# A change to a kernel

A Trainium2 kernel in raw Bass. Each change is traced through the code before it is run; then its result is given, and at the end why.

## The inputs

From the reference program:

~~~python
D_MODEL = 1024
BATCH = 1
SEQ = 256
DEPTH = 1
CTX_LEN = 256
GRID_W = 64
D_CONV = 1024
CONV_W = 3
N_Q_HEADS = 8
N_KV_HEADS = 2
HEAD_DIM = 128
GROUP = N_Q_HEADS // N_KV_HEADS
ROPE_THETA = 10000.0
D_FF = 2816
Q_BLOCK = 128
EPS = 1e-6
N_MOD = 9
Q_W = N_Q_HEADS * HEAD_DIM
KV_W = N_KV_HEADS * HEAD_DIM
PIECE_WIDTHS = (D_CONV, D_CONV, D_CONV, Q_W, KV_W, KV_W, 2 * D_MODEL)
D_IN = int(sum(PIECE_WIDTHS))
SPLITS = tuple(int(s) for s in np.cumsum(PIECE_WIDTHS)[:-1])
DEPTH_2 = 2
CHUNK = 64
A_HEADS = 4
A_WIDTH = D_MODEL
A_HEAD_DIM = A_WIDTH // A_HEADS
CONV_WIDTH = 4
B_HEADS = 8
B_WIDTH = D_MODEL
B_HEAD_DIM = B_WIDTH // B_HEADS
SB_BLOCK = 128
POOL_WINDOWS = (2, 4, 8, 16)
C_GROUPS = len(POOL_WINDOWS)
C_WIDTH = 2 * D_MODEL
C_GROUP_DIM = C_WIDTH // C_GROUPS
N_EVEN = (DEPTH_2 + 1) // 2
N_ODD = DEPTH_2 // 2
EVEN_SPLITS = [A_WIDTH] * 5 + [A_HEADS] * 2 + [B_WIDTH] * 4
EVEN_IN = sum(EVEN_SPLITS)
EVEN_OUT = A_WIDTH + B_WIDTH
ODD_IN = 2 * C_WIDTH
def setup_inputs(seed=0):
    out = dict(first_inputs(seed))
    for name, value in second_inputs(seed + 1).items():
        if name != "x":
            out[name + "_2"] = value
    return out
def setup_inputs(seed=0):
    import zlib
    import numpy as np
    out = dict(_drawn_inputs(seed))
    spreads = {}
    factors = {'q_norm_g': 8.0,
     'k_norm_g': 8.0,
     'post_norm_g_2': 2.909,
     'bias_i_2': 64.0,
     'head_norm_g_2': 4.2}
    for name, (base, spread) in spreads.items():
        noise = np.random.default_rng([zlib.crc32(name.encode()), seed]).standard_normal(out[name].shape)
        drawn = base * np.exp(spread * noise) if base else spread * noise
        out[name] = __import__('jax').numpy.asarray(drawn.astype(out[name].dtype))
    for name, factor in factors.items():
        out[name] = (out[name] * factor).astype(out[name].dtype)
    return out
~~~

## The kernel

This version passes the check below. Parts that the changes do not touch are left out, as marked.

~~~python
from contextlib import ExitStack
from dataclasses import dataclass, field
import numpy as np
import concourse.bass as bass
from concourse import mybir
F32 = mybir.dt.float32
F32R = mybir.dt.float32r
ALU = mybir.AluOpType
ACT = mybir.ActivationFunctionType
AX = mybir.AxisListType.X
D = 1024
T = 256
DFF = 2816
EPS = 1e-6
NEG = -1e30
WR = 6
SR = 4
LOOK = 3
NS = 6
LANES = 3
VEC = {}
_at = 0
for _name, _n in (("n1", 8), ("n2", 8), ("n3", 8), ("fin", 8), ("pre0", 8), ("pre1", 8), ("post0", 8),
# ... lines 24 to 26 left out
    _at += _n
# ... lines 28 to 38 stand in the diff
    def put(name, a):
# ... lines 40 to 44 left out
    perm = np.zeros((128, 128), np.float32)
    perm[swap, p] = 1.0
# ... lines 47 to 51 left out
    sel = np.zeros((128, 4, 128), np.float32)
# ... lines 53 to 58 left out
    col = (t % 64).astype(np.float32)[None, :] * inv[:, None]
    put("cos", np.concatenate([np.cos(row), np.cos(row), np.cos(col), np.cos(col)], 0).astype(np.float32))
    put("sin", np.concatenate([-np.sin(row), np.sin(row), -np.sin(col), np.sin(col)], 0).astype(np.float32))
    cnt = []
    for w in (2, 4, 8, 16):
        cnt += [1.0 / (i + 1) for i in range(w - 1)]
    put("cnt", np.tile(np.array(cnt, np.float32)[None, :], (128, 1)))
    put("eps", np.full((128, 1), EPS, np.float32))
    put("ee", np.full((128, 1), EPS * EPS, np.float32))
    hot = np.zeros((128, 4, 4), np.float32)
# ... lines 69 to 73 left out
class Gemm:
    kind: str
    i: int
    g: int
    w: object
    r0: int
    nk: int
    c0: int
    cols: tuple
    turned: bool
    first: bool
    tiles: list = field(default_factory=list)
# ... lines 86 to 100 left out
class Plan:
    def __init__(self, w):
        self.w = w
        self.seq, self.loads, self.chunks = [], [], []
        self.tile_end, self.tile_free, self.chunk_end = [], [], []
# ... lines 106 to 116 stand in the diff
    def up(self, name, n=1):
        self.count[name] = self.count.get(name, 0) + n
        return name, self.count[name]
    def at(self, name):
        return self.count.get(name, 0)
    def step(self, kind, **kw):
        s = Step(kind, **kw)
        self.seq.append(s)
        return s
    def bank(self, freed):
        b = 4 + self.uses % 3
        self.uses += 1
        before = self.bank_free.get(b)
        self.bank_free[b] = freed
        return b, before
    def load(self, src, nk, freed):
        self.loads.append((src, nk, freed))
        return len(self.loads) - 1
    def tick(self):
        while self.back:
            i = self.turn % min(LANES, len(self.back))
            try:
                next(self.back[i])
                self.turn = i + 1
                return
            except StopIteration:
                self.back.pop(i)
                self.turn = i
    def drain(self):
        while self.back:
# ... lines 147 to 157 stand in the diff
             "v": "ve", "cg": "cge", "vc": "vce", "bg": "bge", "gt": "gte", "mc": "mce", "ga": "gae", "ma": "mae",
             "res": "rse", "eq": "cve", "ek": "cve", "ev": "eve", "eo": "eoe", "ez": "eze", "sq": "sqe", "sk": "ske",
             "sv": "sve", "sz": "sze", "p0": "p0e", "p1": "p1e", "op": "ope", "oz": "oze", "om": "ome"}
    def gemm(self, kind, i, wt, r0, nk, c0, cols, turned=True, g=0, first=False, norm=False):
        n_tiles = 2 if turned else (cols[1] - cols[0]) // 128
        gm = Gemm(kind, i, g, wt, r0, nk, c0, cols, turned, first)
# ... lines 164 to 169 left out
        def run():
            base = len(self.tile_end)
            gm.tiles = list(range(base, base + n_tiles))
            for _ in gm.tiles:
                self.tile_end.append(0)
                self.tile_free.append(self.up(self.EVICT[kind]))
# ... lines 176 to 182 stand in the diff
                        self.marks += 1
                        self.tile_end[t] = self.marks
                else:
                    self.marks += 1
# ... lines 187 to 193 stand in the diff
                    self.step("opp", gemm=gm)
# ... lines 195 to 198 left out
        for _ in range(2 if nk > 8 else 1):
            if self.mods:
                self.mod_part(*self.mods.pop(0))
    def chunk(self, src, m):
        j = len(self.chunks)
# ... lines 204 to 240 stand in the diff
        if pooled:
            self.up("pa", 5)
# ... lines 243 to 279 stand in the diff
            self.gemm("q", i, WIN, 0, 8, 3072 + 256 * i, LAT, first=i == 0)
# ... lines 281 to 298 left out
        self.call(self.drain)
        for i in range(4):
            self.gemm("ma", i, w["w_branch_attn"], 0, 8, 256 * i, (0, T), first=i == 0)
        self.call(self.stats, "s3")
# ... lines 303 to 309 stand in the diff
        self.call(self.norm, 4)
        self.call(lambda: self.back.append(self.final_x()))
        WAB = w["w_in_ab_2"]
        parts = []
        for c in range(2):
            src = WAB[c * 512:c * 512 + 512, 5120:5248].rearrange("(t p) c -> p t c", p=128)
# ... lines 316 to 358 left out
    def norm(self, n, scale=0, row=0):
        if scale:
# ... lines 361 to 367 stand in the diff
        if i == 0:
            self.stats("s6", False)
        self.step("post", a=i)
# ... lines 371 to 391 stand in the diff
                self.call(self.stats, "s2" if n == 1 else "s4")
# ... lines 393 to 400 left out
        todo = None
# ... lines 402 to 483 left out
        for _ in range(5):
# ... lines 485 to 493 left out
        for _ in range(3):
# ... lines 495 to 498 left out
        for _ in range(3):
# ... lines 500 to 505 left out
def build_program(nc, w, out):
# ... lines 507 to 513 stand in the diff
                 "ezt eze sqe ske sve szt sze m1 m1p m1t m2 m2p m3 m3p m4 m4p md1 md2 mhh m5 m5s m5p m5r m6 zh zl "
# ... lines 515 to 521 stand in the diff
        C = sbuf(ctx, "C", [128, NCON])
        X = sbuf(ctx, "X", [128, 8, 512])
# ... lines 524 to 531 stand in the diff
        MOD = sbuf(ctx, "MOD", [128, 72, 2])
# ... lines 533 to 547 stand in the diff
            VV = sbuf(st, "VV", [128, 4, T])
            MC = sbuf(st, "MC", [128, 8, T])
            U = sbuf(st, "U", [128, 2, T + 2])
# ... lines 551 to 558 stand in the diff
            CV = sbuf(st, "CV", [128, 3, T + 3])
# ... lines 560 to 566 stand in the diff
        ES = AC0[:, :, :].rearrange("p a b -> p (a b)")
        def vec(name, i=0, n=1):
            return V[:, VEC[name][0] + i:VEC[name][0] + i + n]
        def con(name, a=0, b=None, rows=128):
            s, e = CON[name]
            return C[0:rows, s + a:(e if b is None else s + b)]
        def mod(i, k, v):
            return MOD[:, 8 * i + k, v:v + 1]
        def parts(j):
            n, m = plan.chunks[j]
            cols = plan.loads[n][0].shape[2]
# ... lines 578 to 580 left out
        NORMED = {1: 0, 2: 16, 3: 32, 4: 40, 5: 48}
# ... lines 582 to 589 stand in the diff
            if s < 2:
# ... lines 591 to 607 stand in the diff
            sp.wait_ge(S["out"], 16 * 8)
        @block.tensor
        def _(pe):
            def ones(name, i):
                sq0, pa0, on0, nb = stat[name]
                n = WIDE[name]
                if name == "s6":
                    slot, parts_ = i % 3, 8
                    pe.wait_ge(S["sq"], sq0 + i + 1)
                else:
                    slot, parts_ = (0, 2, 1)[i], 3
                    if i == 0:
                        pe.wait_ge(S["pa"], pa0 + 5)
                    else:
                        pe.wait_ge(S["sq"], sq0 + 6 + i)
                if i == 0 and nb:
                    pe.wait_ge(S[nb[0]], nb[1])
                pe.matmul(NB[:, 0:n], con("one"), SQ[:, slot, 0:n], start=i == 0, stop=i == parts_ - 1) \
                    .then_inc(S["on"], 1)
            def chunk(s):
# ... lines 628 to 635 left out
                for j, t in enumerate(gm.tiles):
# ... lines 637 to 640 left out
                    for k in range(s.nk):
# ... lines 642 to 666 left out
                        if kk == gm.nk - 1 or (k == s.nk - 1 and j == len(gm.tiles) - 1):
                            mm.then_inc(S["g"], 1)
# ... lines 669 to 673 left out
            for s in seq:
                ps = P[:, s.bank, :]
                if s.free is not None and s.kind not in ("g0", "g1"):
# ... lines 677 to 682 stand in the diff
                        n = s.load + r
                        pe.wait_ge(SW[n % WR], 16 * (n // WR + 1))
                        for k in range(4):
                            kk = 4 * r + k
                            mm = pe.matmul(ps[0:2, 0:256], SC[:, 2 * kk:2 * kk + 2], W[:, n % WR, k, :],
# ... lines 688 to 711 stand in the diff
                        for i in range(6, 8):
# ... lines 713 to 720 left out
                elif s.kind == "qa":
                    for i in range(4):
                        n = 4 * s.a + i
                        pe.wait_ge(S["qs"], n + 1)
# ... lines 725 to 730 stand in the diff
                              rows_of(s.a), start=True, stop=True).then_inc(S["qb"], 1)
                elif s.kind == "rope":
                    ap = head(s.a, s.b)[0]
                    pe.wait_ge(S["qn"], s.c)
                    pe.matmul(ps[:, 0:T], con("perm"), ap, start=True, stop=True).then_inc(S["rm"], 1)
# ... lines 736 to 832 left out
                elif s.kind == "k2":
# ... lines 834 to 836 left out
                    for j, p in enumerate((ps, P[:, s.bank2, :])):
# ... lines 838 to 842 left out
                        pe.matmul(p[:, 128:256], v[:, 1, j * 128:j * 128 + 128], zz[:, T:384], start=False, stop=True) \
# ... lines 844 to 850 stand in the diff
                    pool.wait_ge(S["sq"], sq0 + k + 1)
                    if k > 1:
                        pool.wait_ge(S["pa"], pa0 + k - 1)
                    pool.tensor_tensor(SQ[:, 0, 0:n], SQ[:, 0, 0:n], SQ[:, 1 + (k - 1) % 2, 0:n], ALU.add) \
                        .then_inc(S["pa"], 1)
        @block.scalar
        def _(act):
            own = 0
            def square(name, k, *srcs):
                sq0, pa0, on0, _ = stat[name]
                if name == "s6":
                    slot = k % 3
                    act.wait_ge(S["on"], on0 + max(0, k - 2))
                else:
                    slot = 0 if k == 0 else 1 + (k - 1) % 2
                    if k >= 3:
                        act.wait_ge(S["pa"], pa0 + k - 2)
                    elif on0:
                        act.wait_ge(S["on"], on0)
                    if k == 1 and name == "s3":
                        act.wait_ge(S["qh"], 12)
                    if k == 1 and name == "s5":
                        act.wait_ge(S["m5p"], 4)
                c = 0
                for src, scale in srcs:
                    n = src.shape[1]
                    sq = act.activation(SQ[:, slot, c:c + n], src, ACT.Square, scale=scale)
                    c += n
                sq.then_inc(S["sq"], 1)
# ... lines 880 to 887 left out
            def evict(s):
# ... lines 889 to 893 left out
                for j, t in enumerate(gm.tiles):
# ... lines 895 to 999 left out
                    elif kind == "op":
# ... lines 1001 to 1004 left out
                        act.activation(PV[:, 3 * (c % 2), 16:16 + T], ps, ACT.Copy).then_inc(S["ope"], 1)
                    elif kind == "oz":
                        if g:
                            act.wait_ge(S["ome"], 4 * (g - 1) + k + 1)
                        act.activation(OZ[:, k, :], ps, ACT.Silu).then_inc(S["oze"], 1)
                    elif kind == "om":
                        c = 4 * g + k
                        act.wait_ge(S["ome"], c + 1)
# ... lines 1013 to 1019 stand in the diff
                ps = P[:, s.bank, :]
                if s.kind == "split":
                    n, _ = plan.chunks[s.chunk]
                    a, h, _ = parts(s.chunk)
                    act.wait_ge(SW[n % WR], 16 * (n // WR + 1))
                    if s.chunk >= SR:
                        act.wait_ge(S["g"], plan.chunk_end[s.chunk - SR])
# ... lines 1027 to 1041 stand in the diff
                elif s.kind == "norm":
                    name = HALF[s.a]
                    act.wait_ge(S["on"], stat[name][2] + (8 if name == "s6" else 3))
# ... lines 1045 to 1068 left out
                elif s.kind == "qa":
                    for i in range(4):
                        ap, _, _, (name, v) = head(s.a, i)
                        n = 4 * s.a + i
                        act.wait_ge(S[name], v)
                        if n >= 2:
                            act.wait_ge(S["qh"], n - 1)
                        else:
                            act.wait_ge(S["on"], 6)
                        act.activation(SQ[:, 1 + n % 2, 0:T], ap, ACT.Square).then_inc(S["qs"], 1)
                    act.wait_ge(S["qh"], 4 * s.a + 4)
                    act.activation(rows_of(s.a), ps[0:4, 0:T], ACT.Sqrt, scale=1.0 / 128, bias=con("eps", rows=4)) \
                        .then_inc(S["qr"], 1)
# ... lines 1082 to 1188 left out
        def _(dve):
            own = 0
            def base(n, k, q, cols, scale, r):
                if q >= NS:
                    dve.wait_ge(S["nl"], NORMED[n] + q - NS + 1)
                dve.scalar_tensor_tensor(TS[:, q % NS, 0:T], X[:, k, cols[0]:cols[1]], scale, r, ALU.mult, ALU.mult) \
                    .then_inc(S["nt"], 1)
# ... lines 1196 to 1203 left out
            def evict(s):
# ... lines 1205 to 1208 left out
                for j, t in enumerate(gm.tiles):
# ... lines 1210 to 1249 left out
                    elif kind == "ma":
                        x = X[:, k, 0:T]
                        dve.wait_ge(S["gae"], k + 1)
                        dve.scalar_tensor_tensor(x, x, 1.0, ps, ALU.add, ALU.mult).then_inc(S["mae"], 1)
# ... lines 1254 to 1260 stand in the diff
                        c, ch = 4 * i + 2 * (kind == "ek") + j, (8 if kind == "ek" else 0) + k
                        u, y = CV[:, c % 3, :], TS[:, c % 4, 0:T]
                        dve.wait_ge(S["cve"], c + 1)
                        for m in range(3):
                            if m:
                                dve.wait_ge(S["dv"], own)
# ... lines 1267 to 1291 left out
                        dve.tensor_tensor(y[:, 0:m], cv[:, cur, 16:16 + m], con("cnt", off, off + m), ALU.mult) \
# ... lines 1293 to 1332 left out
            for s in seq:
                ps = P[:, s.bank, :]
                if s.kind == "split":
                    a, h, l = parts(s.chunk)
                    dve.wait_ge(S["wh"], s.chunk + 1)
                    dve.tensor_tensor(l, a, h.bitcast(F32), ALU.subtract).then_inc(S["wl"], 1)
                elif s.kind == "ck":
                    if s.k0 == 0 and s.gemm.first and s.gemm.kind == "q":
                        dve.memset(U[:, :, :], 0.0).then_inc(S["uz"], 1)
                    elif s.k0 == 0 and s.gemm.first and s.gemm.kind == "op" and s.gemm.g == 0:
                        dve.wait_ge(S["g"], end["p0"])
                        dve.memset(PV[:, :, :], 0.0).then_inc(S["pvz"], 1)
# ... lines 1345 to 1422 stand in the diff
                elif s.kind == "norm":
                    if s.a == 4:
                        r2 = RS[:, 0, 256:512]
                        dve.wait_ge(S["tw"], 1)
                        dve.tensor_copy(r2, NB[:, T:2 * T]).then_inc(S["dv"], 1)
                        own += 1
                        dve.tensor_tensor(AM[:, 2, 1, :], vec("fin", 0, 8), vec("pre0", 0, 8), ALU.mult) \
                            .then_inc(S["am"], 1)
# ... lines 1431 to 1491 left out
                    dve.tensor_tensor(tmp, ps[:, 0:T], con("sin"), ALU.mult).then_inc(S["ro"], 1)
                    dve.wait_ge(S["qn"], s.c)
                    dve.tensor_tensor(ap, ap, con("cos"), ALU.mult).then_inc(S["dv"], 1)
# ... lines 1495 to 1531 left out
                        dve.scalar_tensor_tensor(lf, lf, 0.0, t2, ALU.min, ALU.subtract).then_inc(S["dv"], 1)
# ... lines 1533 to 1539 left out
                        dve.tensor_copy(G[:, 4, 128:384], t2).then_inc(S["dv"], 1)
# ... lines 1541 to 1546 left out
                        dve.tensor_scalar(g4, g4, 0.0, -1.0, ALU.max, ALU.mult).then_inc(S["dv"], 1)
# ... lines 1548 to 1564 left out
                    dve.tensor_tensor(wt[:, 0:128], ps[:, 0:128], con("nca"), ALU.add)
                    dve.tensor_tensor(wt[:, 256:384], ps[:, 128:256], con("nca"), ALU.add).then_inc(S["m1t"], 1)
# ... lines 1567 to 1615 left out
                        dve.tensor_copy(zz, p).then_inc(S["dv"], 1)
# ... lines 1617 to 1621 left out
                            dve.tensor_tensor(zz[:, a:a + 128], zz[:, a:a + 128], con("nst"), ALU.add)
                        dve.wait_ge(S["k1"], 2 * n + j + 1)
                        for a in (0, T):
                            td = dve.tensor_tensor(ln[:, a:a + 128], ln[:, a:a + 128], con("m01"), ALU.mult)
# ... lines 1626 to 1680 left out
def kernel(**inputs):
# ... lines 1682 to 1684 left out
    arrays = {}
# ... lines 1686 to 1691 stand in the diff
    arrays["ctxt"] = np.ascontiguousarray(np.asarray(inputs["ctx"])[0].T)
# ... lines 1693 to 1698 left out
~~~

## The check

Each version is built for the chip and then run in the instruction-level simulator with its race detector on. The run must end, and the outputs must be finite and agree with the reference within bounds. A version can fail by a data race, a semaphore race, a deadlock, NaN or inf, wrong values, a read of memory that it has not written, or a refusal by the build. The simulator fills memory that was never written with NaN and refuses most reads of bytes that still belong to an earlier tile. The race detector takes semaphore waits and drains, with what follows from them, as order. Queue order serves between TensorE's matmuls and transposes, except in the row-tile case below; on another engine it does not order a compute instruction's write after an earlier compute instruction's read, whatever the distance. It also counts as data races, when nothing orders them, two engines on one PSUM bank and 32-partition quadrant, reads included; two matmuls from different row tiles of one tiling mode into one bank and quadrant; and two Pool instructions in which different Q7 cores both read or both write the same 16 partitions, the cores being counted from each operand's start partition. A wait on an engine's compute instruction covers its earlier compute instructions. Most reads of SBUF or PSUM bytes last written under another tensor's name are refused, padding included.

## Change 1, to the kernel above

~~~diff
--- before.py
+++ after.py
@@ -28,11 +28,12 @@
 NVEC = _at
 CON = {}
 _at = 0
-for _name, _n in (("id", 128), ("one", 128), ("perm", 128), ("tri", 128), ("m01", 128), ("nst", 128),
-                  ("nca", 128), ("sel", 512), ("cos", 256), ("sin", 256), ("cnt", 26), ("eps", 1), ("ee", 1),
-                  ("hot", 16)):
+for _name, _n in (("id", 128), ("one", 128), ("eps", 1), ("ee", 1), ("hot", 16), ("cnt", 26), ("perm", 128),
+                  ("tri", 128), ("m01", 128), ("nst", 128), ("nca", 128), ("sel", 512), ("cos", 256), ("sin", 256)):
     CON[_name] = (_at, _at + _n)
     _at += _n
+    if _name == "cnt":
+        EARLY = _at
 NCON = _at
 def constants():
     c = np.zeros((128, NCON), np.float32)
@@ -106,11 +107,11 @@
         self.count, self.marks, self.nsplit = {}, 0, 0
         self.bank_free, self.uses = {}, 0
         self.back, self.turn = [], 0
-        self.mods, self.mod_busy, self.mod_done = [], [], set()
-        self.stat, self.nb_free, self.of = {}, None, {}
+        self.mods = []
+        self.stat, self.nb_free = {}, None
         self.end = {}
         self.ready = set()
-        self.prog, self.goal, self.raw_done = [], 0, set()
+        self.prog = []
         self.build()
         for run in self.prog:
             run()
@@ -147,11 +148,8 @@
             self.tick()
     def call(self, fn, *args):
         self.prog.append(lambda: fn(*args))
-    def gone(self, n):
-        return n < 0 or n in self.raw_done or (n in self.of and self.of[n] < self.nsplit)
     def split_to(self, n):
-        self.goal = max(self.goal, min(n, len(self.chunks)))
-        while self.nsplit < self.goal and all(self.gone(i - WR) for i in range(self.chunks[self.nsplit][0] + 1)):
+        while self.nsplit < len(self.chunks) and self.chunks[self.nsplit][0] <= n:
             self.step("split", chunk=self.nsplit)
             self.nsplit += 1
     EVICT = {"fa1": "sil1", "fb1": "hm1", "fx1": "xu1", "fa2": "sil2", "fb2": "hm2", "fx2": "xu2", "q": "qe", "k": "ke",
@@ -176,7 +174,8 @@
             for k0, m, j in parts:
                 while kind == "p0" and first and not {("z", k) for k in range(k0, k0 + m)} <= self.ready:
                     self.tick()
-                self.split_to(j + 1)
+                n = self.chunks[j][0]
+                self.split_to(n + LOOK)
                 last = k0 + m == nk
                 if last:
                     for t in gm.tiles:
@@ -187,7 +186,7 @@
                 self.chunk_end[j] = self.marks
                 self.step("ck", gemm=gm, k0=k0, nk=m, chunk=j, a=int(last))
                 if not (norm and last):
-                    self.split_to(j + LOOK + 2)
+                    self.split_to(n + LOOK + 1)
                 if last and kind in ("eq", "ek"):
                     self.step("cvt", gemm=gm)
                 if last and kind == "op":
@@ -204,37 +203,89 @@
         n = self.load(src, m, [("wh", j + 1), ("wl", j + 1)])
         self.chunks.append((n, m))
         self.chunk_end.append(0)
-        self.of[n] = j
         return j
     def mod_list(self, gs):
         for g in gs:
             for k in range(8):
                 self.mods.append((g, k, 2 if g < 5 else 1))
+    def mod_load(self, g, k):
+        i = (g - 1) * 8 + k
+        src = self.w["w_modt"][i * 128:i * 128 + 128, :].rearrange("p (t c) -> p t c", t=4)
+        return self.load(src, 4, [("md", i + 1)])
     def mod_part(self, g, k, nv):
-        src = self.w["w_mod"][k * 128:k * 128 + 128, g * 1024:g * 1024 + 1024].rearrange("p (t c) -> p t c", c=256)
-        n = self.load(src, 4, [("md", 8 * (g - 2) + k + 1)])
+        n = self.mod_load(g, k)
         def run():
-            if k == 0:
-                while self.mod_busy:
-                    self.tick()
+            self.split_to(n + LOOK)
             self.step("mp", a=g, b=k, c=nv, load=n)
-            self.raw_done.add(n)
-            if k == 7:
-                self.mod_busy.append(g)
-                self.back.insert(0, self.mod_sum(g, nv))
+            self.split_to(n + LOOK + 1)
         self.prog.append(run)
-    def mod_sum(self, g, nv):
-        yield
-        yield
-        self.up("ms")
-        b, f = self.bank(self.up("mo"))
-        self.step("ms", a=g, c=nv, bank=b, free=f)
-        self.mod_busy.remove(g)
-        self.mod_done.add(g)
-    def need(self, *gs):
-        for g in gs:
-            while g not in self.mod_done:
-                self.tick()
+    def pass_over(self, kind, i, wt, nk, c0, cols):
+        gm = Gemm(kind, i, 0, wt, 0, nk, c0, cols, True, kind == "fa1")
+        return gm
+    def part(self, gm, k0, j):
+        if k0 == 0:
+            base = len(self.tile_end)
+            gm.tiles = [base, base + 1]
+            for _ in gm.tiles:
+                self.tile_end.append(0)
+                self.tile_free.append(self.up(self.EVICT[gm.kind]))
+        last = k0 + 4 == gm.nk
+        for t in gm.tiles if last else (0,):
+            self.marks += 1
+            if last:
+                self.tile_end[t] = self.marks
+        self.chunk_end[j] = self.marks
+        self.step("ck", gemm=gm, k0=k0, nk=4, chunk=j, a=int(last))
+    def start(self, scale, shift, fa, fb, chunks):
+        banks = []
+        ga, gb = fa, fb
+        def scales(k):
+            self.step("mp", a=1, b=k, c=2, load=scale[k])
+        def shifts(c):
+            b, f = self.bank(("mv", c + 1))
+            self.step("mm", a=c, load=shift[c], bank=b, free=f)
+            return b
+        def split(i):
+            self.split_to(self.chunks[chunks[i]][0])
+        self.step("cb")
+        for k in range(2):
+            scales(k)
+        self.step("s1", a=0)
+        for k in range(2, 4):
+            scales(k)
+        self.step("s1", a=1)
+        self.step("r1", a=0)
+        self.step("r1", a=1)
+        self.up("sq", 8)
+        self.up("on", 2)
+        self.nb_free = self.up("sr")
+        b = shifts(0)
+        split(0)
+        self.step("mt", a=0, bank=b)
+        self.step("fn", a=0)
+        split(1)
+        b = shifts(1)
+        self.step("mt", a=1, bank=b)
+        self.step("fn", a=1)
+        scales(4)
+        scales(5)
+        self.part(ga, 0, chunks[0])
+        b = shifts(2)
+        self.step("mt", a=2, bank=b)
+        self.step("fn", a=2)
+        self.part(gb, 0, chunks[1])
+        split(2)
+        scales(6)
+        scales(7)
+        b = shifts(3)
+        self.step("mt", a=3, bank=b)
+        self.step("fn", a=3)
+        split(3)
+        self.part(ga, 4, chunks[2])
+        n = self.chunks[chunks[3]][0]
+        self.split_to(n + 1)
+        self.part(gb, 4, chunks[3])
+        self.split_to(n + LOOK)
     def stats(self, name, pooled=True):
         self.stat[name] = (self.at("sq"), self.at("pa"), self.at("on"), self.nb_free)
         self.up("sq", 8)
@@ -243,37 +294,34 @@
         self.up("on", 3 if pooled else 8)
     def build(self):
         w, LAT, ALL = self.w, (256, 512), (0, 512)
-        rows = []
-        def turn():
-            c, g, idx, b = rows.pop(0)
-            self.step("mt", a=c, b=g, c=idx, bank=b)
-        def first(c, g, idx, loads):
-            if c == 3:
-                self.split_to(1 if g else 3)
-            b, f = self.bank(("mv", idx + 1))
-            self.step("mm", a=c, b=g, c=idx, load=loads[0], bank=b, free=f)
-            self.raw_done.update(loads)
-            rows.append((c, g, idx, b))
-            if len(rows) > 1:
-                turn()
-            if c and not g:
-                while rows:
-                    turn()
-                for m in ((), (0,), (1, 2), (3,))[c]:
-                    if m == 0:
-                        self.stats("s1")
-                        self.nb_free = self.up("sr")
-                    self.step("fn", a=m)
-        for c in range(4):
-            for g in (1, 0):
-                loads = []
-                for r in (0, 512):
-                    src = w["w_mod"][r:r + 512, g * 1024 + c * 256:g * 1024 + c * 256 + 256]
-                    loads.append(self.load(src.rearrange("(t p) c -> p t c", p=128), 4, [("mm", len(self.loads) + 1)]))
-                self.call(first, c, g, 2 * c + 1 - g, loads)
+        scale, shift, chunks = {}, {}, []
+        fa = self.pass_over("fa1", 0, w["ffn1_w_in"], 8, 0, ALL)
+        fb = self.pass_over("fb1", 0, w["ffn1_w_in"], 8, DFF, ALL)
+        def shift_load(c):
+            for r in range(2):
+                src = w["w_mod0"][2 * c + r].rearrange("p (t c) -> p t c", t=4)
+                n = self.load(src, 4, [("mm", 2 * c + r + 1)])
+                shift.setdefault(c, n)
+        def weights(gm, k0):
+            src = gm.w[k0 * 128:k0 * 128 + 512, gm.c0:gm.c0 + 256].rearrange("(t p) c -> p t c", p=128)
+            chunks.append(self.chunk(src, 4))
+        for k in range(4):
+            scale[k] = self.mod_load(1, k)
+        shift_load(0)
+        weights(fa, 0)
+        shift_load(1)
+        weights(fb, 0)
+        for k in range(4, 6):
+            scale[k] = self.mod_load(1, k)
+        shift_load(2)
+        for k in range(6, 8):
+            scale[k] = self.mod_load(1, k)
+        shift_load(3)
+        weights(fa, 4)
+        weights(fb, 4)
+        self.call(self.start, scale, shift, fa, fb, chunks)
         self.mod_list([2, 3, 4, 5])
         self.ffn(1, w["ffn1_w_in"], w["ffn1_w_out"], ALL)
-        self.call(self.need, 3, 4)
         self.call(self.norm, 2, 1, 4)
         WIN = w["w_in"]
         for i in range(4):
@@ -303,7 +351,6 @@
         for i in range(4):
             self.gemm("res", i, w["w_out"], 0, 8, 256 * i, (0, T), first=i == 0, norm=i == 3)
         self.call(self.ended, "res")
-        self.call(self.need, 6, 7)
         self.call(self.norm, 3, 2, 7)
         self.mod_list([8])
         self.ffn(2, w["ffn2_w_in"], w["ffn2_w_out"], LAT)
@@ -361,7 +408,6 @@
             self.step("scales", a=scale, b=row)
         self.nb_free = ("two", 1) if n == 4 else self.up("sr")
         self.step("norm", a=n)
-        self.split_to(self.nsplit + LOOK + 1)
     def post(self, i):
         self.ended(f"p{i}")
         self.nb_free = self.up("sr")
@@ -371,21 +417,21 @@
     def gate_rows(self, parts):
         b, f = self.bank(("gfree", 1))
         for c, j in enumerate(parts):
-            self.split_to(j + 1)
+            n = self.chunks[j][0]
+            self.split_to(n + LOOK)
             self.marks += 1
             self.chunk_end[j] = self.marks
             self.step("gr", chunk=j, k0=4 * c, nk=4, bank=b, free=f)
-            self.split_to(j + LOOK + 2)
+            self.split_to(n + LOOK + 1)
         self.ended("gr")
         self.back.append(self.gates(b))
     def ffn(self, n, win, wout, cols):
         a, b = cols
         for f0, f1 in ((0, 12), (12, 22)):
-            for f in range(f0, f1, 2):
+            for f in range(2 if n == 1 and f0 == 0 else f0, f1, 2):
                 self.gemm(f"fa{n}", f, win, 0, 8, f * 128, cols, first=f == 0)
                 self.gemm(f"fb{n}", f, win, 0, 8, DFF + f * 128, cols)
             if f0 == 0:
-                self.call(self.need, 2 if n == 1 else 8)
                 self.call(lambda: self.step("gates", a=n))
             else:
                 self.call(self.ended, "hx", n)
@@ -507,7 +553,7 @@
     with ExitStack() as ctx:
         plan = Plan(w)
         seq, stat, end = plan.seq, plan.stat, plan.end
-        names = ("g wh wl sc mm mr mt mv md ms mo sq pa on sr am gm out sil1 hm1 hh1 hl1 xu1 sil2 hm2 hh2 hl2 xu2 "
+        names = ("g wh wl sc mm mr mt mv md cb sq pa on sr ra ri rb am gm out sil1 hm1 hh1 hl1 xu1 sil2 hm2 hh2 hl2 xu2 "
                  "nt nh nl "
                  "qe ke ve cge vce bge yh yl gte mce gae mae ma2 o2h o2l rse uz yc qs qh qr qi qb qn rm ro rd "
                  "as am1 am2 ae an ap atp at agp oh ol two tw fr fin gr0 gmm gfree gab gq att gz cve cvs cvt cvq eve eoe "
@@ -515,7 +561,7 @@
                  "k1 k1p k1a k1l k1m k2 k2p k2e k3 k3p p0e p1e pst pm ope opc ph pl oze ome rh rl dv pvz")
         S = {n: ctx.enter_context(nc.semaphore(f"s_{n}")) for n in names.split()}
         SW = [ctx.enter_context(nc.semaphore(f"s_w{i}")) for i in range(WR)]
-        SI = [ctx.enter_context(nc.semaphore(f"s_in{i}")) for i in range(4)]
+        SI = [ctx.enter_context(nc.semaphore(f"s_in{i}")) for i in range(7)]
         def sbuf(st, name, shape, dt=F32):
             return st.enter_context(nc.sbuf_tensor(name, shape, dt))
         V = sbuf(ctx, "V", [128, NVEC])
@@ -524,8 +570,10 @@
         W = sbuf(ctx, "W", [128, WR, 4, 256])
         WH = sbuf(ctx, "WH", [128, SR, 4, 256], F32R)
         WL = sbuf(ctx, "WL", [128, SR, 4, 256], F32R)
+        sbuf(ctx, "PAD0", [128, 112])
         XH = sbuf(ctx, "XH", [128, 8, 512], F32R)
         XL = sbuf(ctx, "XL", [128, 8, 512], F32R)
+        sbuf(ctx, "PAD1", [128, 16])
         TS = sbuf(ctx, "TS", [128, NS, 512])
         SQ = sbuf(ctx, "SQ", [128, 3, 512])
         RS = sbuf(ctx, "RS", [128, 2, 512])
@@ -533,15 +581,20 @@
         AM = sbuf(ctx, "AM", [128, 3, 2, 8])
         GM = sbuf(ctx, "GM", [128, 2, 2, 8])
         SC = sbuf(ctx, "SC", [128, 16])
+        RT = AM[:, 2, 1, 0:4]
         AC0 = sbuf(ctx, "AC0", [128, 4, 256])
         P = ctx.enter_context(nc.psum_tensor("P", [128, 8, 512], F32))
         NB = P[:, 7, :]
         GH, GL = {}, {}
         with ExitStack() as st:
+            sbuf(st, "PAD2", [128, 112])
             GH[1], GL[1] = sbuf(st, "GH1", [128, 12, 512], F32R), sbuf(st, "GL1", [128, 12, 512], F32R)
             AC1 = sbuf(st, "AC1", [128, 4, 256])
+            JK = sbuf(st, "JK", [128, 4, 256])
         with ExitStack() as st:
+            sbuf(st, "PAD3", [128, 32])
             YH, YL = sbuf(st, "YH", [128, 8, T], F32R), sbuf(st, "YL", [128, 8, T], F32R)
+            sbuf(st, "PAD4", [128, 64])
             OH, OL = sbuf(st, "OH", [128, 8, T], F32R), sbuf(st, "OL", [128, 8, T], F32R)
             Q = sbuf(st, "Q", [128, 8, T])
             K = sbuf(st, "K", [128, 2, 512])
@@ -551,8 +604,10 @@
             PT = sbuf(st, "PT", [128, 2, 4, T])
             SM = sbuf(st, "SM", [128, 4, 4])
         with ExitStack() as st:
+            sbuf(st, "PAD5", [128, 48])
             GH[2], GL[2] = sbuf(st, "GH2", [128, 12, T], F32R), sbuf(st, "GL2", [128, 12, T], F32R)
         with ExitStack() as st:
+            sbuf(st, "PAD6", [128, 80])
             ZH, ZL = sbuf(st, "ZH", [128, 16, T], F32R), sbuf(st, "ZL", [128, 16, T], F32R)
             G = sbuf(st, "G", [4, 6, 384])
             AT = sbuf(st, "AT", [128, 2, 4])
@@ -560,7 +615,9 @@
             E = {n: sbuf(st, f"E{n}", [128, 2, 2, T]) for n in "qkvoz"}
             EW = sbuf(st, "EW", [128, 2, 384])
         with ExitStack() as st:
+            sbuf(st, "PAD7", [128, 64])
             RH, RL = sbuf(st, "RH", [128, 16, T], F32R), sbuf(st, "RL", [128, 16, T], F32R)
+            sbuf(st, "PAD8", [128, 72])
             PH, PL = sbuf(st, "PH", [128, 2, 4, T], F32R), sbuf(st, "PL", [128, 2, 4, T], F32R)
             OZ = sbuf(st, "OZ", [128, 4, T])
             PV = sbuf(st, "PV", [128, 6, 16 + T])
@@ -582,8 +639,8 @@
         READY = {"fa1": ("nl", 0), "q": ("nl", 16), "fa2": ("nl", 32), "eq": ("nl", 40), "op": ("nl", 48), "mc": ("yl", 0),
                  "ma": ("ol", 0), "res": ("o2l", 0), "p0": ("zl", 0), "p1": ("rl", 0)}
         SUMS = {"fx1": "s2", "fx2": "s4", "res": "s3", "p0": "s5", "p1": "s7"}
-        HALF = {1: "s1", 2: "s2", 3: "s3", 4: "s4", 5: "s6"}
-        WIDE = {"s1": 512, "s2": 512, "s3": T, "s4": 512, "s5": T, "s6": T, "s7": T}
+        HALF = {2: "s2", 3: "s3", 4: "s4", 5: "s6"}
+        WIDE = {"s2": 512, "s3": T, "s4": 512, "s5": T, "s6": T, "s7": T}
         def rows_of(s):
             return MC[0:4, 7, :] if s == 2 else RS[0:4, 1, T * s:T * s + T]
         def head(s, i):
@@ -591,17 +648,25 @@
                 return Q[:, 4 * s + i, :], vec("qg"), True, ("qe", 4 * s + i + 1)
             c = T * (i % 2)
             return K[:, i // 2, c:c + T], vec("kg"), c > 0, ("ke", i // 2 + 1)
+        def squares(v, i):
+            return TS[:, i, :] if v == 0 else SQ[:, i, :] if i < 3 else TS[:, 4, :]
         block = ctx.enter_context(nc.Block())
         @block.sync
         def _(sp):
+            for v, acc in enumerate((AC0, AC1)):
+                sp.dma_start(acc[:, :, :], w["cc"][v:v + 1, :].partition_broadcast(128)
+                             .rearrange("p o (t c) -> p (o t) c", t=4)).then_inc(SI[4 + 2 * v], 16)
             for i, (src, m, _) in enumerate(plan.loads):
                 if i >= WR:
                     for name, v in plan.loads[i - WR][2]:
                         sp.wait_ge(S[name], v)
                 sp.dma_start(W[:, i % WR, 0:m, 0:src.shape[2]], src).then_inc(SW[i % WR], 16)
-                if i == 3:
+                if i == 1:
                     sp.dma_start(X[:, :, 256:512], w["xt"].rearrange("(k p) t -> p k t", p=128)).then_inc(SI[2], 16)
+                if i == 2:
                     sp.dma_start(X[:, :, 0:256], w["ctxt"].rearrange("(k p) t -> p k t", p=128)).then_inc(SI[3], 16)
+                if i == 19:
+                    sp.dma_start(C[:, EARLY:NCON], w["consts"][:, EARLY:NCON]).then_inc(SI[5], 16)
             for k in range(8):
                 sp.wait_ge(S["pst"], 8 + k + 1)
                 sp.dma_start(out[k * 128:k * 128 + 128, :], X[:, k, 256:512]).then_inc(S["out"], 16)
@@ -677,6 +742,20 @@
                     pe.wait_ge(S[s.free[0]], s.free[1])
                 if s.kind == "ck":
                     chunk(s)
+                elif s.kind == "s1":
+                    pe.wait_ge(SI[1], 16)
+                    for i in range(4):
+                        pe.wait_ge(S["sq"], 4 * s.a + i + 1)
+                        for k in range(2):
+                            for t in range(2):
+                                c = 256 * k + 128 * t
+                                mm = pe.matmul(P[:, s.a, t:t + 1], squares(s.a, i)[:, c:c + 128], con("one", 0, 1),
+                                               start=i + k + t == 0, stop=i == 3 and k == 1 and t == 1)
+                    mm.then_inc(S["on"], 1)
+                elif s.kind == "r1":
+                    pe.wait_ge(S["ra"], 3 * s.a + 2)
+                    pe.matmul(NB[:, 0:256] if s.a == 0 else P[:, 2, 0:256], con("one"),
+                              TS[:, 5, 256 * s.a:256 * s.a + 256], start=True, stop=True).then_inc(S["rb"], 1)
                 elif s.kind == "mm":
                     pe.wait_ge(S["sc"], 1)
                     for r in range(2):
@@ -688,24 +767,12 @@
                                            start=kk == 0, stop=kk == 7)
                         mm.then_inc(S["mm"], 1)
                 elif s.kind == "mt":
-                    pe.wait_ge(S["mr"], s.c + 1)
-                    pe.wait_ge(SI[1], 16)
-                    for j in range(2):
-                        mm = pe.matmul(ps[:, 256 + 2 * j:258 + 2 * j], TS[0:2, s.c % NS, 128 * j:128 * j + 128],
-                                       con("id", 0, 2, 2), start=True, stop=True)
+                    pe.wait_ge(S["mr"], s.a + 1)
+                    for j in range(2):
+                        c = 256 * (s.a % 2) + 128 * j
+                        mm = pe.matmul(ps[:, 256 + 2 * j:258 + 2 * j], RS[0:2, 1, c:c + 128], con("id", 0, 2, 2), start=True,
+                                       stop=True)
                     mm.then_inc(S["mt"], 1)
-                elif s.kind == "fn" and s.a == 0:
-                    for i in range(3):
-                        ones("s1", i)
-                elif s.kind == "ms":
-                    pe.wait_ge(S["md"], 8 * (s.a - 1))
-                    for v in range(s.c):
-                        acc = (AC0, AC1)[v]
-                        for j in range(8):
-                            mm = pe.matmul(ps[:, 2 * j + v:2 * j + v + 1],
-                                           acc[:, j // 2, (j % 2) * 128:(j % 2) * 128 + 128], con("one", 0, 1),
-                                           start=True, stop=True)
-                    mm.then_inc(S["ms"], 1)
                 elif s.kind == "norm":
                     name = HALF[s.a]
                     if name == "s6":
@@ -725,6 +792,7 @@
                         pe.matmul(ps[0:4, 0:T], con("hot", 4 * i, 4 * i + 4), SQ[:, 1 + n % 2, 0:T], start=i == 0,
                                   stop=i == 3).then_inc(S["qh"], 1)
                 elif s.kind == "qb":
+                    pe.wait_ge(SI[5], 16)
                     if s.b == 0:
                         pe.wait_ge(S["qi"], s.a + 1)
                     pe.matmul(ps[:, 0:T], con("sel", 128 * s.b, 128 * s.b + 128, 4),
@@ -844,7 +912,7 @@
                             .then_inc(S["k3p"], 1)
         @block.gpsimd
         def _(pool):
-            for name in ("s1", "s2", "s3", "s4", "s5", "s7"):
+            for name in ("s2", "s3", "s4", "s5", "s7"):
                 sq0, pa0, _, _ = stat[name]
                 n = WIDE[name]
                 for k in range(1, 6):
@@ -1013,7 +1081,7 @@
                         act.activation(RH[:, c, :], TS[:, 4 + c // 2 % 2, T * (c % 2):T * (c % 2) + T], ACT.Copy) \
                             .then_inc(S["rh"], 1)
             act.dma_start(V[:, :], w["vecs"]).then_inc(SI[0], 16)
-            act.dma_start(C[:, :], w["consts"]).then_inc(SI[1], 16)
+            act.dma_start(C[:, 0:EARLY], w["consts"][:, 0:EARLY]).then_inc(SI[1], 16)
             act.wait_ge(SI[0], 16)
             act.activation(SC[:, :], vec("c", 0, 16), ACT.Silu).then_inc(S["sc"], 1)
             for s in seq:
@@ -1027,15 +1095,40 @@
                     act.activation(h, a, ACT.Copy).then_inc(S["wh"], 1)
                 elif s.kind == "ck" and s.a:
                     evict(s)
+                elif s.kind == "cb":
+                    for v, acc in enumerate((AC0, AC1)):
+                        act.wait_ge(SI[4 + 2 * v], 16)
+                        act.activation(acc[:, :, :], acc[:, :, :], ACT.Silu).then_inc(S["cb"], 1)
+                elif s.kind == "mm":
+                    act.wait_ge(S["mm"], 2 * s.a + 2)
+                    if s.a >= 2:
+                        act.wait_ge(S["mt"], s.a - 1)
+                    act.activation(RS[0:2, 1, 256 * (s.a % 2):256 * (s.a % 2) + 256], ps[0:2, 0:256], ACT.Copy) \
+                        .then_inc(S["mr"], 1)
+                elif s.kind == "s1":
+                    if s.a == 0:
+                        act.wait_ge(SI[1], 16)
+                        act.activation(RS[:, 1, 0:1], con("eps"), ACT.Sqrt)
+                    act.wait_ge(SI[2 + s.a], 16)
+                    for i in range(4):
+                        act.activation(squares(s.a, i).rearrange("p (k t) -> p k t", k=2),
+                                       X[:, 2 * i:2 * i + 2, 256 - 256 * s.a:512 - 256 * s.a], ACT.Square) \
+                            .then_inc(S["sq"], 1)
+                elif s.kind == "r1":
+                    v = s.a
+                    act.wait_ge(S["on"], v + 1)
+                    act.activation(RT[:, 2 * v:2 * v + 2], P[:, v, 0:2], ACT.Sqrt, scale=1.0 / D, bias=con("eps")) \
+                        .then_inc(S["ra"], 1)
+                    act.wait_ge(S["ri"], v + 1)
+                    for t in range(2):
+                        dg = act.activation(TS[:, 5, 256 * v + 128 * t:256 * v + 128 * t + 128], con("id"), ACT.Copy,
+                                            scale=RT[:, 2 * v + t:2 * v + t + 1])
+                    dg.then_inc(S["ra"], 1)
+                    act.wait_ge(S["rb"], v + 1)
+                    cp = act.activation(RS[:, 0, 256 - 256 * v:512 - 256 * v], NB[:, 0:256] if v == 0 else P[:, 2, 0:256],
+                                        ACT.Copy)
+                    cp.then_inc(S["sr" if v else "ra"], 1)
                 elif s.kind == "fn":
-                    if s.a == 0:
-                        act.wait_ge(SI[2], 16)
-                        act.wait_ge(SI[3], 16)
-                        for k in range(8):
-                            square("s1", k, (X[:, k, :], 1.0))
-                        act.wait_ge(SI[1], 16)
-                        act.wait_ge(S["on"], 3)
-                        act.activation(RS[:, 0, :], NB, ACT.Sqrt, scale=1.0 / D, bias=con("eps")).then_inc(S["sr"], 1)
                     for k in (2 * s.a, 2 * s.a + 1):
                         for v, cols in ((0, (256, 512)), (1, (0, 256))):
                             high(1, k, 2 * k + v, cols, mod(0, k, v))
@@ -1254,7 +1347,7 @@
                         dve.wait_ge(S["mae"], k + 1)
                         dve.tensor_tensor(x, x, MC[:, k, :], ALU.add).then_inc(S["ma2"], 1)
                     elif kind == "res":
-                        dve.wait_ge(S["mo"], 4)
+                        dve.wait_ge(S["md"], 40)
                         dve.scalar_tensor_tensor(X[:, k, 256:512], ps, mod(5, k, 0), X[:, k, 256:512], ALU.mult,
                                                  ALU.add).then_inc(S["rse"], 1)
                     elif kind in ("eq", "ek"):
@@ -1345,78 +1438,54 @@
                         dve.wait_ge(S["pvz"], 1)
                     if s.a:
                         evict(s)
-                elif s.kind == "mm":
-                    dve.wait_ge(S["mm"], 2 * s.c + 2)
-                    if s.c >= NS:
-                        dve.wait_ge(S["mt"], s.c - NS + 1)
-                    dve.tensor_copy(TS[0:2, s.c % NS, 0:256], ps[0:2, 0:256]).then_inc(S["mr"], 1)
                 elif s.kind == "mt":
-                    c, g = s.a, s.b
-                    dve.wait_ge(S["mt"], s.c + 1)
+                    c = s.a
+                    dve.wait_ge(S["mt"], c + 1)
                     dve.wait_ge(SI[0], 16)
+                    dve.wait_ge(S["md"], 2 * c + 2)
                     for v in range(2):
-                        td = dve.tensor_tensor(MOD[:, 8 * g + 2 * c:8 * g + 2 * c + 2, v], ps[:, 256 + v:256 + v + 3:2],
-                                               vec("bmod", 8 * g + 2 * c, 2), ALU.add)
-                        if g == 1:
-                            td.then_inc(S["dv"], 1)
-                            own += 1
-                    if g == 1:
-                        dve.wait_ge(S["dv"], own)
-                        for v in range(2):
-                            td = dve.scalar_tensor_tensor(AM[:, 0, v, 2 * c:2 * c + 2], MOD[:, 8 + 2 * c:10 + 2 * c, v],
-                                                          1.0, vec("n1", 2 * c, 2), ALU.add, ALU.mult)
+                        dve.tensor_tensor(MOD[:, 2 * c:2 * c + 2, v], ps[:, 256 + v:256 + v + 3:2], vec("bmod", 2 * c, 2),
+                                          ALU.add)
+                        td = dve.scalar_tensor_tensor(AM[:, 0, v, 2 * c:2 * c + 2], MOD[:, 8 + 2 * c:10 + 2 * c, v],
+                                                      1.0, vec("n1", 2 * c, 2), ALU.add, ALU.mult)
                     td.then_inc(S["mv"], 1)
+                elif s.kind == "r1":
+                    v = s.a
+                    dve.wait_ge(S["ra"], 3 * v + 1)
+                    dve.reciprocal(RT[:, 2 * v:2 * v + 2], RT[:, 2 * v:2 * v + 2]).then_inc(S["ri"], 1)
                 elif s.kind == "fn":
-                    if s.a == 0:
-                        dve.wait_ge(SI[2], 16)
-                        dve.wait_ge(SI[3], 16)
-                        dve.wait_ge(S["sr"], 1)
-                        for a in (256, 0):
-                            dve.reciprocal(RS[:, 0, a:a + 256], RS[:, 0, a:a + 256]).then_inc(S["dv"], 1)
-                            own += 1
-                        dve.wait_ge(S["dv"], own)
-                        dve.wait_ge(S["mt"], 4)
                     todo = None
+                    dve.wait_ge(S["mv"], s.a + 1)
                     for k in (2 * s.a, 2 * s.a + 1):
-                        dve.wait_ge(S["mv"], 2 * (k // 2) + 2)
                         for v, cols in ((0, (256, 512)), (1, (0, 256))):
-                            base(1, k, 2 * k + v, cols, AM[:, 0, v, k:k + 1], RS[:, 0, cols[0]:cols[1]])
+                            q = 2 * k + v
+                            dve.wait_ge(S["sr" if v else "ra"], 1 if v else 3)
+                            base(1, k, q, cols, AM[:, 0, v, k:k + 1], RS[:, 0, cols[0]:cols[1]])
                             if todo:
                                 low(1, *todo)
-                            todo = (k, 2 * k + v, cols, mod(0, k, v))
+                            todo = (k, q, cols, mod(0, k, v))
                     low(1, *todo)
                 elif s.kind == "mp":
                     n, g, k = s.load, s.a, s.b
                     dve.wait_ge(SW[n % WR], 16 * (n // WR + 1))
-                    if k == 0:
-                        dve.wait_ge(S["sc"], 1)
-                        if g > 2:
-                            dve.wait_ge(S["ms"], g - 2)
-                    else:
-                        dve.wait_ge(S["md"], 8 * (g - 2) + k)
+                    if s.c == 2 and 8 * (g - 1) + k:
+                        dve.wait_ge(S["md"], 8 * (g - 1) + k)
                     for v in range(s.c):
-                        acc, c = (AC0, AC1)[v], SC[:, 2 * k + v:2 * k + v + 1]
-                        if k == 0:
-                            td = dve.tensor_scalar(acc[:, :, :], W[:, n % WR, :, :], c, None, ALU.mult)
-                        else:
-                            td = dve.scalar_tensor_tensor(acc[:, :, :], W[:, n % WR, :, :], c, acc[:, :, :], ALU.mult,
-                                                          ALU.add)
+                        dve.wait_ge(S["cb"], v + 1)
+                        a = W[:, n % WR, :, :]
+                        col = mod(g, k, v)
+                        td = dve.tensor_tensor_reduce(a if v == s.c - 1 else JK[:, :, :], a, (AC0, AC1)[v][:, :, :], 1.0, vec("bmod", 8 * g + k), ALU.mult,
+                                                      ALU.add, col)
                     td.then_inc(S["md"], 1)
-                elif s.kind == "ms":
-                    g = s.a
-                    dve.wait_ge(S["ms"], g - 1)
-                    for v in range(s.c):
-                        td = dve.tensor_tensor(MOD[:, 8 * g:8 * g + 8, v], ps[:, v:v + 15:2], vec("bmod", 8 * g, 8), ALU.add)
-                    td.then_inc(S["mo"], 1)
                 elif s.kind == "scales":
-                    dve.wait_ge(S["mo"], s.b - 1)
+                    dve.wait_ge(S["md"], 8 * s.b)
                     for v in range(2 if s.a < 2 else 1):
                         dve.scalar_tensor_tensor(AM[:, s.a, v, :], MOD[:, 8 * s.b:8 * s.b + 8, v], 1.0,
                                                  vec("n2" if s.a == 1 else "n3", 0, 8), ALU.add, ALU.mult) \
                             .then_inc(S["am"], 1)
                 elif s.kind == "gates":
                     i = 2 if s.a == 1 else 8
-                    dve.wait_ge(S["mo"], i - 1)
+                    dve.wait_ge(S["md"], 8 * i)
                     for v in range(3 - s.a):
                         td = dve.tensor_scalar(GM[:, s.a - 1, v, :], MOD[:, 8 * i:8 * i + 8, v], 0.5, None, ALU.mult)
                     td.then_inc(S["gm"], 1)
@@ -1686,6 +1755,11 @@
     for name in WEIGHTS:
         a = np.asarray(inputs[name])
         arrays[name] = np.ascontiguousarray(a[0] if a.shape[0] == 1 else a)
+    wm = arrays.pop("w_mod")
+    arrays["w_mod0"] = np.ascontiguousarray(
+        wm[:, 0:1024].reshape(2, 4, 128, 4, 256).transpose(3, 0, 2, 1, 4)).reshape(8, 128, 1024)
+    arrays["w_modt"] = np.ascontiguousarray(wm[:, 1024:].T)
+    arrays["cc"] = np.stack([np.asarray(inputs["c"])[0], np.asarray(inputs["c_ctx"])])
     arrays["vecs"] = vectors(inputs)
     arrays["consts"] = constants()
     arrays["xt"] = np.ascontiguousarray(np.asarray(inputs["x"])[0].T)
~~~

### Trace

1. Hunks in order.
- `CON` is reordered. `EARLY` is the end of `cnt`: 128+128+1+1+16+26 = 300.
- Plan loses `of`, `raw_done`, `mod_busy` and `need`. `split_to` now counts loads.
- `mod_load`, `part` and `start` are new. `start` does `self.up("on", 2)`. The s1 `stats` call, worth `on` 3, goes with the old `first`.
- `norm`, `gate_rows` and `ffn` lose their `need` calls.
- Semaphores: `ms` and `mo` leave, `cb ra ri rb` arrive, and `SI` grows to 7.
- Buffers: pads, `JK`, and `RT` inside `AM`. `squares` uses TS slots 0-4 and SQ.
- SP: `cc` broadcasts, and late constants at load 19.
- PE: `s1` (banks 0, 1), `r1` (bank 7, bank 2), `mt` from RS row 1. `ms` goes.
- Pool drops s1.
- ACT: `cb`, `mm`, `s1`, `r1`.
- DVE: `mt`, `r1`, `fn`, and `mp` as `tensor_tensor_reduce`. Waits on `mo` become waits on `md`.
- Host arrays: `w_mod0`, `w_modt`, `cc`.

2. Layout. `w_mod0` is reshaped to (2,4,128,4,256) and transposed (3,0,2,1,4). Row 2c+r therefore holds K = 512r+128t+p against columns 256c+j, which is what `SC[:, 2 * kk:2 * kk + 2]` with kk = 4r+k multiplies. `w_modt` row (g-1)*1024+128k+p is column g*1024+128k+p, so one partition holds one output's 1024 weights and `AC0` holds silu(c) along the free axis. The two orders agree.

3. Is `vec("bmod", ...)` read before V lands? DVE's first `mp` waits SW, then `cb` ≥ 1. ACT issued `cb` after `act.wait_ge(SI[0], 16)`, so the V load is ordered through `cb`.

4. `mp` reuse. For c = 2, v = 0 writes JK and v = 1 overwrites W in place. The next one waits `md` 8(g-1)+k, which orders JK against JK. With c = 1 only W and MOD are written. The slot returns to SP at ("md", i+1), after both reads. `md` after g=2 is 16, after g=4 is 32, after g=5 is 40; `gates`, `scales` and `res` use 16, 32 and 40.
Are g=2's parts emitted before `gates`? The ten remaining gemms of the first group pop ten parts, so 8 are out. All of ffn1 has 20 fa/fb gemms plus 8 fx1 gemms, the latter popping two each: 36 pops for 32 parts.

5. First loads: 0-3 scales, 4-5 shift 0, 6 fa, 7-8 shift 1, 9 fb, 10-11 scales, 12-13 shift 2, 14-15 scales, 16-17 shift 3, 18-19 weights. Load 6 needs `md` 1, load 10 needs `mm` 1, load 18 needs `mm` 5, load 19 needs `mm` 6. Each of those comes earlier in the `start` sequence than the step using the new load. No cycle arises here.

6. PSUM in `start`. `s1` sets start only on the first matmul, at column 0. Column 1 then finds clear bits in that bank and overwrites, as the Trainium skill's PSUM page states. ACT reads bank 0 and PE's `r1` waits `ra` 2; ACT reads bank 1 and the second `r1` waits `ra` 5.
Does the gemm collide with ACT's read of bank 2? `cp` raises `sr` to 1, DVE's v=1 `base` waits `sr` 1, and `nl` follows from it. `READY` lists fa1 with `nl`, and fa1 waits on `nl`. The per-k value is in left-out lines.
`mm`/`mt` banks run 4, 5, 6, 4; the fourth waits `mv` ≥ 1.

7. TS and RS. PE reads TS slots 0-3 before `on` 1, then ACT raises `ra` to 3, and DVE's first `base` into slot 0 waits for 3. Slots 4 and 5 (second sums and diagonals) come after `sr` 1, already awaited at q = 1. RS row-1 halves alternate, and `mm` a = 2 waits `mt` 1 before rewriting half 0. No race shows.

8. Late constants. SP issues them at load 19, and PE waits `SI[5]` in `qb` before `sel`. DVE's `cos` and `sin` come after rope, which depends on `qn`, itself downstream of `qb`. Those reads appear ordered; some neighbouring lines are left out.

9. Numbers that depended on s1's old counts. `sq` remains 8: two `s1` steps of four. `on` was 3 for s1 (three `ones("s1", i)`), and is now 2: one `mm.then_inc(S["on"], 1)` per `s1` step. Planned uses follow: stat["s2"][2] is 2, and ACT's `norm` waits 2+3 = 5.
Does any literal remain? The `qa` branch on ACT reads
`if n >= 2: act.wait_ge(S["qh"], n - 1)` / `else: act.wait_ge(S["on"], 6)`.
It lies between the hunks at old lines 1027 and 1254, so it is unchanged. Six used to be 3 (s1) + 3 (s2).

10. Can `on` reach 6 before n = 0 of `qa`? s2 is pooled, `self.up("on", 3 if pooled else 8)`, so after s2 the total is 2+3 = 5. The next increment is `ones("s3", 0)` on PE. That needs `pa` ≥ pa0+5 from Pool, whose adds need `sq` from ACT's s3 squares. `square` for s3 at k = 1 has `act.wait_ge(S["qh"], 12)`, and `qh` 12 means all three `qa` steps of four heads are done. Also, `self.call(self.stats, "s3")` stands after the `ma` gemms, which use attention output.
So ACT at `qa` n = 0 waits for a sixth `on`; that needs s3 squares further down ACT's own queue, behind `qs` and `qh`. PE meanwhile waits `qs` ≥ 1, which ACT never raises. The cycle is closed and independent of timing.

11. Might something hidden increment `on`? The plan calls `up("on", ...)` only in `start` and `stats`, and later waits use those absolute counts. An extra increment would have upset them in the passing code, where s1 + s2 gave exactly the 6 used here.

12. Remaining places. `JK` adds 4 KiB to the first stacked group, which holds GH1, GL1 and AC1; it is reused by the Q/K/V group. The total cannot be formed from the printed lines. The operand form of `tensor_tensor_reduce` with an AP initial value is not settled by the Trainium skill, and both tensor inputs start at partition 0.

13. Weighing. Steps 2 to 8 give no race or unwritten read. Steps 9 and 10 give a certain stall on every schedule: ACT waits `on` ≥ 6 when only 5 can arrive. The forecast is that the run goes through ffn1 and into the first query-norm step, then stops in deadlock.

Verdict before the run: it deadlocks (chance of passing: 4 in 100).

### Result

The version deadlocked.

~~~text
DeadlockException: Deadlock detected!
simulate(): machine quiescent with 49 timeline(s) still parked — deadlock:
  core 0 I-11370: parked on SemWait { wait: SyncWait { sync_type: semaphore, id: 110, ant_name: Some("s_sq"), wait_mode: sem_ge_imm, wait_value: Some(18), wait_reg: None }, receive_overhead_ns: 35 }
  core 0 I-11913: parked on SemWait { wait: SyncWait { sync_type: semaphore, id: 112, ant_name: Some("s_on"), wait_mode: sem_ge_imm, wait_value: Some(6), wait_reg: None }, receive_overhead_ns: 8 }
  core 0 I-14743: parked on SemWait { wait: SyncWait { sync_type: semaphore, id: 153, ant_name: Some("s_qr"), wait_mode: sem_ge_imm, wait_value: Some(1), wait_reg: None }, receive_overhead_ns: 7 }
[cut]
~~~

## Trying a fix

Steps 9 and 10 found this fault: the message's `s_on` wait for 6 is ACT's literal in `qa`. `s_sq` 18 is Pool's first `s3` add. The list is cut. The repair can wait for the planned total before `s3`, which is 5; other printed `on` waits need no change.

~~~diff
--- before.py
+++ after.py
@@ -1168,5 +1168,5 @@
                             act.wait_ge(S["qh"], n - 1)
                         else:
-                            act.wait_ge(S["on"], 6)
+                            act.wait_ge(S["on"], stat["s3"][2])
                         act.activation(SQ[:, 1 + n % 2, 0:T], ap, ACT.Square).then_inc(S["qs"], 1)
                     act.wait_ge(S["qh"], 4 * s.a + 4)
~~~

`stat["s3"][2]` is recorded before `s3` adds its own counts, so it is 2 + 3 = 5, and the last `s2` read of SQ raises that fifth count. The wait still protects the SQ slots and can now end. The patch takes no space. The risk is a second fault that the stopped run did not show: in the late constants, the reuse of the bytes of `JK`, or the values of the modulation. Printed waits order these, so a pass is likely. Chance of passing: 82 in 100.

The patched version passed the check.

The run confirms that heads 0 and 1 need only the count of 5 and that no second fault stood behind the stall; the patched version was not run on a chip. The patch cures the fault and gives up no overlap and no part of the change. The forecast's "Printed waits order these" is too wide: the order for the late constants and for the reuse of the bytes of `JK` rests partly on left-out lines, so it was a guess there.

## Why change 1 failed

The deciding rule comes from the code's counts: a wait above every increment that can precede it never ends. Before the change, three `ones("s1", i)` and three of s2 made the literal exact, so ACT rewrote SQ slots 1 and 2 only after PE had read them. A chip would hang too, since unsatisfiable semaphore waits are a cause of hangs in the Trainium skill's page on debugging hangs; not run there.

The trace in hindsight. Steps 9 and 10 decided it, and both hold. One sentence of step 1 is false: of the three functions it names, only `ffn` loses a `need` call. The other two `need` calls go from `build`, while `norm` loses a `split_to` call and `gate_rows` has its `split_to` calls changed. The forecast did not rest on it.

Step 4's eight fx1 gemms and step 6's per-k `nl` wait rested on left-out lines. Step 8 was hedged for the same reason, and step 11 covers only the printed calls of `up`.

The patched version keeps the rest of change 1. So its build and simulator run accept the space with `JK`, and `tensor_tensor_reduce` with its AP initial value, left open in step 12.

To carry over. When a change alters how many increments a stage gives a running semaphore, recompute every later wait on it, above all literals such as `act.wait_ge(S["on"], 6)` that the planner's counts do not adjust.
